# A change to a kernel

A Trainium2 kernel in Tile. Each change is traced through the code before it is run; then its result is given, and at the end why.

## The inputs

From the reference program:

~~~python
D_MODEL = 1024
BATCH = 1
SEQ = 512
DEPTH = 2
CHUNK = 64
Q_BLOCK = 128
HEAD_DIM = 64
D_MIX = D_MODEL
A_HEADS = 6
A_LEFT_CHUNKS = 8
A_REL_MAX = 128
A_NUM_REL = CHUNK + A_REL_MAX
B_HEADS = 5
IDX_HEADS = 8
IDX_DIM = 32
TOPK_MAX = 256
C_HEADS = 5
C_Q_RANK = 384
C_KV_RANK = 256
C_NOPE = 64
C_ROPE = 32
C_V = 64
D_FF = 2816
ROPE_THETA = 10000.0
EPS = 1e-6
NEG = -1e30
A_W = A_HEADS * HEAD_DIM
B_W = B_HEADS * HEAD_DIM
C_W = C_HEADS * C_V
IN_SIZES = (A_W, A_W, A_W, B_W, B_W, B_W, IDX_HEADS * IDX_DIM, IDX_DIM, IDX_HEADS,
            C_Q_RANK, C_KV_RANK, C_ROPE)
D_IN = 3 * A_W + 3 * B_W + IDX_HEADS * IDX_DIM + IDX_DIM + IDX_HEADS + C_Q_RANK + C_KV_RANK + C_ROPE
DEPTH_2 = 1
N_MEM = 256
FOX_HEADS = D_MODEL // HEAD_DIM
FOX_W = FOX_HEADS * HEAD_DIM
SB_HEADS = D_MODEL // HEAD_DIM
SB_W = SB_HEADS * HEAD_DIM
LRU_W = D_MODEL
LRU_BLOCKS = D_MODEL // HEAD_DIM
LRU_BW = LRU_W // LRU_BLOCKS
LRU_CONV = 4
LRU_C = 8.0
MEM_HEADS = 4
MEM_W = MEM_HEADS * MEM_HD
def setup_inputs(seed=0):
    out = dict(first_inputs(seed))
    for name, value in second_inputs(seed + 1).items():
        if name != "x":
            out[name + "_2"] = value
    return out
def setup_inputs(seed=0):
    import zlib
    import numpy as np
    out = dict(_drawn_inputs(seed))
    spreads = {}
    factors = {'ffn1_norm': 3.017,
     'mix_norm': 2.918,
     'a_rel_bias': 4.658,
     'c_q_norm': 8.0,
     'c_kv_norm': 8.0,
     'ffn2_norm': 3.848,
     'attn_norm_g_2': 6.161,
     'mem_norm_g_2': 8.0,
     'fox_q_norm_g_2': 8.0,
     'fox_k_norm_g_2': 8.0,
     'lru_conv_b_2': 4.781,
     'lru_b_a_2': 46.94,
     'lru_b_x_2': 40.879,
     'mem_q_norm_g_2': 8.0,
     'mem_k_norm_g_2': 8.0,
     'b_gate_2': 29.943,
     'ffn_norm_g_2': 14.202,
     'ffn_conv_b_2': 40.447}
    for name, (base, spread) in spreads.items():
        noise = np.random.default_rng([zlib.crc32(name.encode()), seed]).standard_normal(out[name].shape)
        drawn = base * np.exp(spread * noise) if base else spread * noise
        out[name] = __import__('jax').numpy.asarray(drawn.astype(out[name].dtype))
    for name, factor in factors.items():
        out[name] = (out[name] * factor).astype(out[name].dtype)
    return out
~~~

## The kernel

This version passes the check below. Parts that the changes do not touch are left out, as marked.

~~~python
import numpy as np
from contextlib import ExitStack
import concourse.bass as bass
import concourse.tile as tile
from concourse import mybir
import concourse._compat as _compat
def _warn_once_fixed(msg, *args, **kwargs):
    pass
_compat.warn_once_per_call_stack = _warn_once_fixed
_compat.log.warn_once_per_call_stack = _warn_once_fixed
FT = mybir.dt.float32
FR = mybir.dt.float32r
AF = mybir.ActivationFunctionType
OP = mybir.AluOpType
P = 128
S = 512
D = 1024
KD = 8
DFF = 2816
NF = 22
HALVES = ((0, 12), (12, 22))
DEPTH = 2
NEG = -1e30
EPS = 1e-6
A_H, B_H, C_H = 6, 5, 5
OFF = (0, 128, 384, 768)
YAT = ((0, 0), (0, 1), (1, 0), (3, 0), (3, 1), (1, 1), (2, 0), (2, 1))
BANKS = {"pd": 2, "pm": 1, "pa": 2, "pt": 2, "po": 1}
TBUFS = {"tiny": 3, "ta": 5, "t8": 1}
FBUFS = {"f": 4, "g": 2, "fa": 2}
SLOTS = {"hs": 8, "ys": 8, "qk": 4, "v": 4, "e": 2, "pt": 4}
PRM = {}
NPRM = 0
def _prm(name, n):
    global NPRM
    PRM[name] = NPRM
    NPRM += n
for _l in range(DEPTH):
    _prm(f"ffn1_{_l}", 8)
    _prm(f"mix_{_l}", 8)
    _prm(f"ffn2_{_l}", 8)
    _prm(f"cq_{_l}", 3)
    _prm(f"ckv_{_l}", 2)
_prm("final", 8)
for _n, _c in (("attn2", 8), ("memn", 8), ("ffnn2", 8), ("fqg", 1), ("fkg", 1), ("cw", 32), ("cb", 8), ("ba", 8),
               ("bx", 8), ("lam", 8), ("mqg", 2), ("mkg", 2), ("bg", 32), ("fcw", 66), ("fcb", 22), ("bf", 1)):
    _prm(_n, _c)
def _cols(W, cols):
    K = W.shape[0]
    return W[:, cols].reshape(K // P, P, len(cols)).transpose(1, 0, 2).reshape(P, -1)
def _tiles(W, n=P):
    K, N = W.shape
    return np.ascontiguousarray(
        W.reshape(K // P, P, N // n, n).transpose(2, 1, 0, 3).reshape(N // n, P, K // P * n))
def _down(W):
    out = []
    for a, b in HALVES:
        g = (b - a) // 2
        h = W[a * P:b * P].reshape(2, g, P, 8, P).transpose(3, 0, 2, 1, 4).reshape(16, P, g * P)
        out.append(np.ascontiguousarray(h))
    return out
def _rot_table(dim, rows):
    inv = (np.float32(10000.0) ** (-np.arange(0, dim, 2, dtype=np.float32) / np.float32(dim))).astype(np.float32)
    ang = (np.arange(S, dtype=np.float32)[None, :] * inv[:, None]).astype(np.float32)
    c, s = np.cos(ang).astype(np.float32), np.sin(ang).astype(np.float32)
    c = np.concatenate([c, c], 0)
    s = np.concatenate([-s, s], 0)
    r = rows // dim
    return np.tile(c, (r, 1)), np.tile(s, (r, 1))
def layout(i):
    i = {k: np.asarray(v) for k, v in i.items()}
    o = {}
    o["xT"] = np.ascontiguousarray(i["x"][0].T.reshape(KD, P, S))
    pc = []
    for l in range(DEPTH):
        for n in ("ffn1_norm", "mix_norm", "ffn2_norm", "c_q_norm", "c_kv_norm"):
            pc.append(i[n][l].reshape(-1, P).T)
    pc.append(i["final_norm"].reshape(-1, P).T)
    j = {k[:-2]: v[0] if k != "mem_2" else v for k, v in i.items() if k.endswith("_2")}
    for n in ("attn_norm_g", "mem_norm_g", "ffn_norm_g"):
        pc.append(j[n].reshape(-1, P).T)
    for n in ("fox_q_norm_g", "fox_k_norm_g"):
        pc.append(np.tile(j[n], 2)[:, None])
    pc.append(j["lru_conv_w"].reshape(32, P).T)
    for n in ("lru_conv_b", "lru_b_a", "lru_b_x", "lru_lambda", "mem_q_norm_g", "mem_k_norm_g"):
        pc.append(j[n].reshape(-1, P).T)
    pc.append(j["b_gate"].reshape(32, P).T)
    pc.append(j["ffn_conv_w"].reshape(66, P).T)
    pc.append(j["ffn_conv_b"].reshape(22, P).T)
    pc.append(np.concatenate([j["b_forget"], np.zeros(P - 16, np.float32)])[:, None])
    o["prm"] = np.ascontiguousarray(np.concatenate(pc, 1))
    o["memT"] = np.ascontiguousarray(j["mem"][0].T.reshape(KD, P, 256))
    w = j["w_in"]
    at = {"fq": 0, "fk": 1024, "fv": 2048, "ff": 3072, "lx": 3088, "lg": 4112, "sq": 5136, "sk": 6160, "sv": 7184,
          "mq": 8208}
    for n in ("fq", "fk", "lx", "lg", "sq", "sk", "mq"):
        o[f"w2{n}"] = _tiles(w[:, at[n]:at[n] + D])
    for n in ("fv", "sv"):
        v = w[:, at[n]:at[n] + D].reshape(2, 4, P, 4, 256).transpose(3, 0, 2, 1, 4).reshape(8, P, 1024)
        o[f"w2{n}"] = np.ascontiguousarray(v)
    o["w2ff"] = np.ascontiguousarray(_cols(w, np.arange(3072, 3088)))
    o["w2gt"] = _tiles(w[:, 9232:])
    for n in ("a", "x"):
        b = j[f"lru_w_{n}"].reshape(8, 2, 64, 64)
        z = np.zeros((8, P, P), np.float32)
        z[:, :64, :64] = b[:, 0]
        z[:, 64:, 64:] = b[:, 1]
        o[f"w2l{n}_"] = np.ascontiguousarray(z.transpose(1, 0, 2).reshape(P, 1024))
    o["w2mk"] = _tiles(j["w_mem_kv"][:, :D])
    o["w2mv"] = np.ascontiguousarray(
        j["w_mem_kv"][:, D:].reshape(4, 2, P, 2, 512).transpose(3, 0, 2, 1, 4).reshape(8, P, 1024))
    o["w2br"] = np.concatenate([_tiles(j["w_branch"][n]) for n in range(4)])
    o["w2o"] = _tiles(j["w_out"])
    o["w2ug"] = _tiles(j["w_up"][:, :DFF])
    o["w2uv"] = _tiles(j["w_up"][:, DFF:])
    o["w2da"], o["w2db"] = _down(j["w_down"])
    for l in range(DEPTH):
        for f in (1, 2):
            o[f"wg{f}_{l}"] = _tiles(i[f"ffn{f}_w_gate"][l])
            o[f"wu{f}_{l}"] = _tiles(i[f"ffn{f}_w_up"][l])
            o[f"wd{f}a_{l}"], o[f"wd{f}b_{l}"] = _down(i[f"ffn{f}_w_down"][l])
        w = i["w_in"][l]
        r32 = np.arange(32)
        sw = np.concatenate([r32[16:], r32[:16]])
        ar = np.arange
        tl = [ar(2112, 2240), ar(2240, 2368), np.concatenate([2368 + r32, 2368 + sw, 3048 + r32, np.tile(ar(2400, 2408), 4)])]
        tl += [ar(a, a + P) for a in (2408, 2536, 2664, 2792, 2920)]
        tl += [ar(a, a + P) for a in (0, 384, 128, 512, 256, 640)]
        tl += [ar(a, a + P) for a in (1152, 1472, 1280, 1600)] + [np.concatenate([ar(1408, 1472), ar(1728, 1792)])]
        o[f"win_{l}"] = np.ascontiguousarray(np.stack([_cols(w, t) for t in tl]))
        av = w[:, 768:1152].reshape(4, 2, P, 384).transpose(0, 2, 1, 3).reshape(4, P, 768)
        o[f"wav_{l}"] = np.ascontiguousarray(av)
        bv = w[:, 1792:2112].reshape(4, 2, P, 320).transpose(0, 2, 1, 3).reshape(4, P, 640)
        o[f"wbv_{l}"] = np.ascontiguousarray(bv)
        uq = i["c_w_uq"][l]
        hq = []
        for h in range(C_H):
            b = 96 * h
            hq.append(np.concatenate([ar(b, b + 64), b + 64 + r32, b + 64 + sw]))
        o[f"wuq_{l}"] = np.ascontiguousarray(np.stack([_cols(uq, t) for t in hq]))
        ukv = i["c_w_ukv"][l].reshape(256, C_H, 2, 64).transpose(0, 2, 1, 3).reshape(256, 2, 320)
        o[f"wukv_{l}"] = np.ascontiguousarray(ukv.reshape(2, P, 2, 320).transpose(2, 1, 0, 3).reshape(2, P, 640))
        o[f"wo_{l}"] = _tiles(i["w_out"][l])
        rel = np.clip(ar(P)[:, None] + 384 - ar(S)[None, :], -63, 128) + 63
        o[f"rel_{l}"] = np.ascontiguousarray(i["a_rel_bias"][l][:, rel])
    cb, sb = _rot_table(64, P)
    ci, si = _rot_table(32, P)
    c1, s1 = _rot_table(32, 32)
    o["tabs"] = np.stack([cb, sb, ci, si, np.concatenate([c1, s1, c1, s1], 0)])
    e = np.eye(32, dtype=np.float32)
    fold = np.zeros((P, P), np.float32)
    fold[0:32] = np.tile(e, (1, 4))
    fold[32:64] = np.tile(e, (1, 4))
    o["cst"] = np.ascontiguousarray(np.concatenate([np.eye(P, dtype=np.float32), fold], 1))
    return o
class Build:
    def __init__(self, ctx, tc, I):
        self.tc, self.nc, self.I = tc, tc.nc, I
        nc = self.nc
        e = ctx.enter_context
        self.hlp = e(tc.tile_pool(name="hlp", bufs=1))
        self.wp = e(tc.tile_pool(name="wp", bufs=3))
        self.xp = e(tc.tile_pool(name="xp", bufs=1))
        self.fp = e(tc.tile_pool(name="fp", bufs=7))
        self.sp = e(tc.tile_pool(name="sp", bufs=2))
        self.cp = e(tc.tile_pool(name="cp", bufs=1))
        self.np_ = e(tc.tile_pool(name="np_", bufs=1))
        self.tp = e(tc.tile_pool(name="tp", bufs=6))
        self.pp = e(tc.tile_pool(name="pp", bufs=1, space=bass.MemoryType.PSUM))
        self.dp = e(tc.tile_pool(name="dp", bufs=1, space=bass.MemoryType.DRAM))
        self.prm = self.cp.tile([P, NPRM], FT, name="prm")
        nc.sync.dma_start(self.prm, I["prm"])
        self.cst = self.cp.tile([P, 2 * P], FT, name="cst")
        nc.sync.dma_start(self.cst, I["cst"])
        self.ident = self.cst[:, :P]
        sm = self.cp.tile([P, 16], FT, name="sm")
# ... lines 177 to 182 left out
    def consts(self):
        nc = self.nc
        BF = mybir.dt.bfloat16
# ... lines 186 to 189 left out
        self.idb = c.tile([P, P], BF, name="idb")
# ... lines 191 to 194 left out
        self.chm = c.tile([P, P], BF, name="chm")
# ... lines 196 to 199 left out
        self.sbm = c.tile([P, P], BF, name="sbm")
# ... lines 201 to 204 left out
        self.fxm = c.tile([P, P], BF, name="fxm")
# ... lines 206 to 217 left out
    def hl(self, tag):
        return self.hlp.tile([P, 2, S], FR, name=tag, bufs=SLOTS[tag])
    def f(self, tag="f"):
        return self.fp.tile([P, S], FT, name=tag, bufs=FBUFS[tag])
    def mx(self):
        return self.xp.tile([P, S], FT, name="x", bufs=8)
    def ps(self, tag="pd"):
        return self.pp.tile([P, S], FT, name=tag, bufs=BANKS[tag])
    def tiny(self, n=1, tag="tiny"):
        t = self.tp.tile([P, 8], FT, name=tag, bufs=TBUFS[tag])
        return t[:, :n]
    def g(self, name, k=0):
        c = PRM[name] + k
        return self.prm[:, c:c + 1]
    def load_x(self, first):
        for k in range(KD):
            t = self.mx()
            self.nc.sync.dma_start(t, self.I["xT"][k])
            self.x.append(t)
            if first and k in (0, 2):
                self.early.append(self.weights(first.pop(0), D))
    def weights(self, ap, n):
        nc = self.nc
        raw = self.wp.tile([P, 1024], FT, name="raw", bufs=2)
        h = self.wp.tile([P, 1024], FR, name="wh", bufs=4)
        lo = self.wp.tile([P, 1024], FR, name="wl", bufs=4)
        nc.sync.dma_start(raw[:, :n], ap)
        nc.scalar.activation(h[:, :n], raw[:, :n], AF.Copy)
        self.wc += 1
        e = nc.vector if self.wc % 2 else nc.gpsimd
        e.tensor_sub(lo[:, :n], raw[:, :n], h[:, :n].bitcast(FT))
        return h, lo
    def split(self, dst, src, rows=slice(0, P), cols=slice(0, S), eng=None):
        nc = self.nc
        nc.scalar.activation(dst[rows, 0, cols], src, AF.Copy)
        (eng or nc.vector).tensor_sub(dst[rows, 1, cols], src, dst[rows, 0, cols].bitcast(FT))
    def mm3(self, out, wh, wl, xh, xl, start, stop):
        mm = self.nc.tensor.matmul
        mm(out, wh, xh, start=start, stop=False)
        mm(out, wh, xl, start=False, stop=False)
        mm(out, wl, xh, start=False, stop=stop)
    def proj(self, out, w, hs, off=0, m=P, stride=None, start=True, stop=True):
        wh, wl = w
        stride = stride or m
        n = len(hs)
        for k, h in enumerate(hs):
            c = slice(k * stride + off, k * stride + off + m)
            self.mm3(out, wh[:, c], wl[:, c], h[:, 0, :], h[:, 1, :], start and k == 0, stop and k == n - 1)
    def rstd(self, xs, d):
        acc = None
        for x in xs:
            acc = self.square(acc, x)
        pb, y = self.rstd_of(acc, d)
        rb = self.np_.tile([P, S], FT, name="rb", bufs=1)
        self.nc.scalar.activation(rb, pb, AF.Copy)
        return rb, y
    def square(self, acc, x):
        nc = self.nc
        q = self.f("g")[:, :x.shape[-1]]
        nc.scalar.activation(q, x, AF.Square)
        if acc is None:
            return q
        nc.gpsimd.tensor_add(acc, acc, q)
        return acc
    def rstd_of(self, acc, d):
        nc = self.nc
        pt = self.ps("pm")
        for t in range(4):
            nc.tensor.matmul(pt[:, t:t + 1], acc[:, t * P:(t + 1) * P], self.ones[:, 0:1], start=True, stop=True)
        m, y = self.tiny(4), self.np_.tile([P, 8], FT, name="rc", bufs=2)[:, :4]
        nc.vector.tensor_scalar(m, pt[:, 0:4], 1.0 / d, EPS, op0=OP.mult, op1=OP.add)
        self.rsqrt(y, m, 4)
        for t in range(4):
            nc.tensor.transpose(pt[:, t * P:(t + 1) * P], y[:, t:t + 1].to_broadcast([P, P]), self.ident)
        return pt, y
    def rsqrt(self, y, m, n):
        nc = self.nc
        e = self.tiny(n)
        nc.vector.memset(e, -0.5)
        nc.gpsimd.tensor_tensor(y, m, e, op=OP.pow)
        t = self.tiny(n)
        for _ in range(1):
            nc.vector.tensor_mul(t, y, y)
            nc.vector.tensor_mul(t, t, m)
            nc.vector.tensor_scalar(t, t, -0.5, 1.5, op0=OP.mult, op1=OP.add)
            nc.vector.tensor_mul(y, y, t)
    def scaled(self, x, g, tag="hs"):
        nc = self.nc
        t = self.hl(tag)
        nc.scalar.activation(t[:, 0, :], x, AF.Copy, scale=g)
        nc.vector.scalar_tensor_tensor(t[:, 1, :], x, g, t[:, 0, :].bitcast(FT), op0=OP.mult, op1=OP.subtract)
        return t
    def norm(self, name, spill=False):
        hs = [self.scaled(self.x[k], self.g(name, k)) for k in range(KD)]
        rb, rc = self.rstd(self.x, D)
        if spill:
            self.xd = self.dp.tile([KD, P, S], FT, name="xd", bufs=2)
            for k in range(KD):
                self.nc.sync.dma_start(self.xd[k], self.x[k])
        return hs, rb, rc
    def add_back(self, n, po):
        t = self.f("fa")
        self.nc.sync.dma_start(t, self.xd[n])
        self.x[n] = self.mx()
        self.nc.vector.tensor_add(self.x[n], t, po)
    def hidden_tag(self, n):
        return "ys" if n < 8 else "qk" if n < 12 else "v" if n < 16 else "e" if n < 18 else "pt"
    def ffn(self, f, l):
        nc, I = self.nc, self.I
        hs, rb, _ = self.norm(f"ffn{f}_{l}")
# ... lines 328 to 353 left out
    def head(self, q, k, rows, bias, v, sub, y, mask=None, tmp=None):
        nc = self.nc
        st = self.sp.tile([P, 1280], FT, name="st")
# ... lines 357 to 371 left out
    def stick(self, q, k, rows, v, sub, y, tmp):
        nc = self.nc
        st = self.sp.tile([P, 1280], FT, name="st")
# ... lines 375 to 388 left out
    def mix_values(self, st, v, sub, y, tmp):
        nc = self.nc
        po = self.ps("po")
        for j in range(4):
            pt = self.ps("pt")
            for i in range(j, 4):
                nc.tensor.transpose(pt[:, i * P:(i + 1) * P], st[:, OFF[i] + j * P:OFF[i] + (j + 1) * P], self.ident)
            w = self.hl("pt") if j != 3 else w1
            if j == 1:
                w1 = w
# ... lines 399 to 402 left out
    def packed(self, j):
        return slice(0, P) if j == 3 else slice(j * P, S)
    def vview(self, v):
        return v.rearrange("p a b -> p (a b)").rearrange("p (j h x d) -> p j h x d", j=4, h=2, x=2)
    def pv(self, po, v, j, sub, w, c, start, stop):
        va = v.rearrange("p a b -> p (a b)")
        o = j * 256 + sub * P
        b = self.packed(j)
        self.nc.tensor.matmul(po[:, c], va[:, o:o + P], w[:, 0, b], start=start, stop=False)
        self.nc.tensor.matmul(po[:, c], va[:, o:o + P], w[:, 1, b], start=False, stop=stop)
    def fold(self, po, y, tmp):
        t = self.f("fa") if tmp is None else tmp
        self.nc.scalar.activation(t[0:64], po[64:128], AF.Copy)
        self.nc.vector.tensor_add(y, po[0:64], t[0:64])
    def values(self, ps, vs, t, rc, heads, off=0):
        nc = self.nc
        for p, v in enumerate(vs):
            nh = min(2, heads - 2 * p)
            src = ps[:, off + p * P:off + p * P + nh * 64].rearrange("p (h d) -> p h d", d=64)
            vv = self.vview(v)
            nc.scalar.activation(vv[:, t, :nh, 0, :], src, AF.Copy, scale=rc)
            nc.vector.scalar_tensor_tensor(vv[:, t, :nh, 1, :], src, rc, self.vview(v.bitcast(FT))[:, t, :nh, 0, :],
                                           op0=OP.mult, op1=OP.subtract)
    def tokens(self, hs, ws, wn, kg, n, done, nt=4):
        K = len(hs)
        for t in range(nt):
            out = self.ps()
            c = slice(t * P, (t + 1) * P)
            for k in range(K):
                wh, wl = ws[k // kg]
                o = (k % kg) * wn
                self.mm3(out[:, :n], hs[k][:, 0, c], hs[k][:, 1, c], wh[:, o:o + n], wl[:, o:o + n],
                         k == 0, k == K - 1)
            done(t, out)
    def rope(self, ps, rb, scale, tab, r, rows=slice(0, P), tag="qk", src=None):
# ... lines 438 to 451 left out
    def plain(self, ps, rb, scale):
        nc = self.nc
        f = self.f()
        nc.vector.scalar_tensor_tensor(f, ps, scale, rb, op0=OP.mult, op1=OP.mult)
        t = self.hl("qk")
        self.split(t, f, eng=nc.gpsimd)
        return t
    def table(self, k):
        t = self.mx()
        self.nc.sync.dma_start(t, self.I["tabs"][k])
        return t
    def out_tile(self, y):
        t = self.hl("ys")
        self.split(t, y, eng=self.nc.gpsimd)
        return t
    def mix(self, l):
        nc, I = self.nc, self.I
        hs, rb, rc = self.norm(f"mix_{l}", spill=True)
        ci, si, tk = (self.table(k) for k in (2, 3, 4))
        win = I[f"win_{l}"]
        def tile_of(n):
            w = self.weights(win[n], D)
            ps = self.ps()
            self.proj(ps, w, hs)
            return ps
        yslots = {}
        def yout(head):
            t, s = divmod(head, 2)
            a, b = YAT[t]
            if a not in yslots:
                yslots[a] = self.hlp.tile([P, 2, S], FT, name="ys", bufs=SLOTS["ys"])
            return yslots[a][64 * s:64 * s + 64, b, :]
        qi = [self.rope(tile_of(n), rb, 1.0, (ci, si), 16, tag="pt") for n in range(2)]
        ps = tile_of(2)
        f, g, kr = self.f(), self.f("g"), self.mx()
        nc.vector.tensor_mul(f, ps, rb)
        nc.sync.dma_start(g[96:112], f[80:96])
        nc.sync.dma_start(g[112:128], f[64:80])
        pk, pw = self.ps("pm"), self.ps("pa")
        for t in range(4):
            nc.tensor.transpose(pw[:, 8 * t:8 * t + 8], f[96:104, t * P:(t + 1) * P], self.ident[96:104, 96:104])
        iw = self.np_.tile([P, 4, 16], FT, name="iw").rearrange("p a b -> p (a b)")
        nc.vector.tensor_scalar(iw[:, :32], pw[:, :32], 0.0625, None, op0=OP.mult)
        nc.vector.tensor_mul(f[0:96], f[0:96], tk[0:96])
        nc.tensor.matmul(pk, self.cst[:64, P:2 * P], f[:64], start=True, stop=True)
        ki = self.hl("pt")
        self.split(ki, pk)
        nc.gpsimd.tensor_mul(g[96:128], g[96:128], tk[96:128])
        nc.scalar.activation(g[64:96], g[96:128], AF.Copy)
        nc.gpsimd.tensor_add(kr[64:96], f[64:96], g[64:96])
        cq, ckv = [], []
        acc = None
        for n in range(3):
            f = self.f()
            nc.vector.tensor_mul(f, tile_of(3 + n), rb)
            cq.append(self.scaled(f, self.g(f"cq_{l}", n), "ys"))
            acc = self.square(acc, f)
        rq, _ = self.rstd_of(acc, 384)
        mq, rk = self.mx(), self.mx()
        nc.vector.tensor_scalar(mq[0:64], rq[0:64], 96.0 ** -0.5, None, op0=OP.mult)
        nc.vector.scalar_tensor_tensor(mq[64:128], rq[64:128], 96.0 ** -0.5, tk[64:128], op0=OP.mult, op1=OP.mult)
        acc = None
        for n in range(2):
            f = self.f()
            nc.vector.tensor_mul(f, tile_of(6 + n), rb)
            ckv.append(self.scaled(f, self.g(f"ckv_{l}", n), "ys"))
            acc = self.square(acc, f)
        pb, rkc = self.rstd_of(acc, 256)
        nc.scalar.activation(rk, pb, AF.Copy)
        sel = [None] + [self.mx() for _ in range(3)]
        def scores(i):
            n = (i + 1) * P
            t = slice(i * P, (i + 1) * P)
            sc = sel[i][:, :n]
            for h in range(8):
                r = slice(32 * (h % 4), 32 * (h % 4) + 32)
                q = qi[h // 4]
                ps = self.ps("pa")
                self.mm3(ps[:, :n], q[r, 0, t], q[r, 1, t], ki[r, 0, :n], ki[r, 1, :n], True, True)
                e = self.f("fa")
                nc.scalar.activation(e[:, :n], ps[:, :n], AF.Relu)
                if h:
                    nc.vector.scalar_tensor_tensor(sc, e[:, :n], iw[:, 8 * i + h:8 * i + h + 1], sc, op0=OP.mult, op1=OP.add)
                else:
                    nc.vector.tensor_scalar(sc, e[:, :n], iw[:, 8 * i + h:8 * i + h + 1], None, op0=OP.mult)
            nc.vector.memset(sc[0:64, n - 64:n], NEG)
        def topk():
            for i in range(1, 4):
                sc = sel[i][:, :(i + 1) * P]
                for _ in range(16):
                    m8 = self.tiny(8, "t8")
                    nc.vector.max(m8, sc)
                    nc.vector.match_replace(sc, m8, sc, -3e38)
                    yield
                nc.vector.tensor_scalar(sc, sc, -2e38, NEG, op0=OP.is_gt, op1=OP.mult)
        rounds = topk()
        def some(n):
            for _ in range(n):
                next(rounds, None)
        for i in range(1, 4):
            scores(i)
        wa = [self.weights(I[f"wav_{l}"][g], 768) for g in range(4)]
        av = [self.hl("v") for _ in range(3)]
        self.tokens(hs, wa, 384, 2, 384, lambda t, p: self.values(p, av, t, rc[:, t:t + 1], A_H))
        wkn = wv = cv = None
        def chunked(p):
            q = self.plain(tile_of(8 + 2 * p), rb, 0.125)
            k = self.plain(tile_of(9 + 2 * p), rb, 1.0)
            for s in range(2):
                bt = self.mx()
                nc.sync.dma_start(bt, I[f"rel_{l}"][2 * p + s])
                nc.gpsimd.memset(bt[0:64, 448:512], NEG)
                self.head(q, k, slice(64 * s, 64 * s + 64), lambda i: bt[:, S - (i + 1) * P:], av[p], s, yout(2 * p + s))
        kn = {}
        def latent(h):
            p, s = divmod(h, 2)
            if p not in kn:
                m = P if p < 2 else 64
                kn[p] = self.ps()
                self.proj(kn[p][:m], wkn, ckv, off=p * P, m=m, stride=320)
            k = self.hl("qk")
            f = self.f()
            a = slice(64 * s, 64 * s + 64)
            nc.vector.tensor_mul(f[0:64], kn[p][a], rk[a])
            nc.sync.dma_start(f[64:96], kr[64:96])
            self.split(k, f[0:96], rows=slice(0, 96), eng=nc.gpsimd)
            w = self.weights(I[f"wuq_{l}"][h], 384)
            pq = self.ps()
            self.proj(pq, w, cq)
            f, g = self.f(), self.f("g")
            nc.vector.tensor_mul(f, pq, mq)
            nc.scalar.activation(g[64:96], f[96:128], AF.Copy)
            nc.vector.tensor_add(f[64:96], f[64:96], g[64:96])
            q = self.hl("qk")
            self.split(q, f[0:96], rows=slice(0, 96), eng=nc.gpsimd)
            self.head(q, k, slice(0, 96), lambda i: self.zero.to_broadcast([P, (i + 1) * P]), cv[p], s, yout(11 + h),
                      mask=self.chm)
        def sparse(p):
            r = slice(0, P if p < 2 else 64)
            psq = tile_of(14 + 2 * p)
            q = self.rope(psq, rb, 0.125, (cb, sb), 32, r)
            if p < 2:
                k = self.rope(tile_of(15 + 2 * p), rb, 1.0, (cb, sb), 32, r)
            else:
                k = self.rope(psq, rb, 1.0, (cb, sb), 32, r, src=slice(64, 128))
            for s in range(2 if p < 2 else 1):
                self.head(q, k, slice(64 * s, 64 * s + 64),
                          lambda i: sel[i][:, :(i + 1) * P] if i else self.zero.to_broadcast([P, P]),
                          bv[p], s, yout(6 + 2 * p + s), mask=lambda i: None if i else self.chm)
        chunked(0)
        some(4)
        wkn = self.weights(I[f"wukv_{l}"][0], 640)
        wv = self.weights(I[f"wukv_{l}"][1], 640)
        cv = [self.hl("v"), self.hl("e"), self.hl("e")]
        self.tokens(ckv, [wv], 320, 2, 320, lambda t, p: self.values(p, cv, t, rkc[:, t:t + 1], C_H))
        chunked(1)
        some(8)
        chunked(2)
        some(8)
        for h in range(C_H):
            latent(h)
            some(8 if h < 4 else 48)
        cb, sb = self.table(0), self.table(1)
        wb = [self.weights(I[f"wbv_{l}"][g], 640) for g in range(4)]
        bv = [self.hl("v") for _ in range(3)]
        self.tokens(hs, wb, 320, 2, 320, lambda t, p: self.values(p, bv, t, rc[:, t:t + 1], B_H))
        for p in range(3):
            sparse(p)
        ys = [self.hl("hs") for _ in range(KD)]
        order = (0, 1, 2, 6, 7, 3, 4, 5)
        for k in order:
            a, b = YAT[k]
            self.split(ys[k], yslots[a][:, b, :])
        po = {}
        w = {}
        def part(n, ks):
            if n not in po:
                w[n] = self.weights(I[f"wo_{l}"][n], D)
                po[n] = self.ps("pa" if n == 2 else "pd")
            for k in ks:
                c = slice(k * P, (k + 1) * P)
                self.mm3(po[n], w[n][0][:, c], w[n][1][:, c], ys[k][:, 0, :], ys[k][:, 1, :], k == 0, k == 5)
        for n in range(3):
            part(n, order[:-1])
        for n in range(3):
            part(n, order[-1:])
            self.add_back(n, po[n])
        for n in range(3, KD):
            part(n, order)
            self.add_back(n, po[n])
    def final_norm(self):
        nc = self.nc
        gfa = self.prm[:, PRM["attn2"]:PRM["attn2"] + 8]
        nc.vector.tensor_mul(gfa, gfa, self.prm[:, PRM["final"]:PRM["final"] + 8])
        hs, a1, a2 = [], None, None
        for k in range(KD):
            hs.append(self.scaled(self.x[k], gfa[:, k:k + 1]))
            a1 = self.square(a1, self.x[k])
            q = self.f()
            nc.scalar.activation(q, self.x[k], AF.Square, scale=self.g("final", k))
            if k:
                nc.vector.tensor_add(a2, a2, q)
            else:
                a2 = q
        pt = self.ps("pm")
        for t in range(4):
            c = slice(t * P, (t + 1) * P)
            nc.tensor.matmul(pt[:, t:t + 1], a1[:, c], self.ones[:, 0:1], start=True, stop=True)
            nc.tensor.matmul(pt[:, 4 + t:5 + t], a2[:, c], self.ones[:, 0:1], start=True, stop=True)
        m, y = self.tiny(8), self.np_.tile([P, 8], FT, name="rc", bufs=2)
        nc.vector.tensor_scalar(m[:, 0:4], pt[:, 0:4], 1.0 / D, EPS, op0=OP.mult, op1=OP.add)
        nc.vector.tensor_scalar(m[:, 4:8], pt[:, 4:8], 1.0 / D, None, op0=OP.mult)
        nc.vector.scalar_tensor_tensor(m[:, 4:8], m[:, 0:4], EPS, m[:, 4:8], op0=OP.mult, op1=OP.add)
        self.rsqrt(y, m, 8)
        rb = self.np_.tile([P, S], FT, name="rb", bufs=1)
        for t in range(4):
            nc.tensor.transpose(pt[:, t * P:(t + 1) * P], y[:, 4 + t:5 + t].to_broadcast([P, P]), self.ident)
        nc.scalar.activation(rb, pt, AF.Copy)
        pt, r1 = self.ps("pm"), self.f()
        for t in range(4):
            nc.tensor.transpose(pt[:, t * P:(t + 1) * P], y[:, t:t + 1].to_broadcast([P, P]), self.ident)
        nc.scalar.activation(r1, pt, AF.Copy)
        self.xd = self.dp.tile([KD, P, S], FT, name="xd", bufs=2)
        for k in range(KD):
            nc.vector.scalar_tensor_tensor(self.x[k], self.x[k], self.g("final", k), r1, op0=OP.mult, op1=OP.mult)
            nc.sync.dma_start(self.xd[k], self.x[k])
        return hs, rb, y[:, 4:8]
    def col_rms(self, fs, sel, d, n):
        acc = None
        for f in fs:
            acc = self.square(acc, f)
        return self.col_sum_rms(acc, sel, d, n)
    def col_sum_rms(self, acc, sel, d, n, bank="pm"):
        nc = self.nc
        nt = acc.shape[-1] // P
        pt = self.pb = self.ps(bank)
        for t in range(nt):
            nc.tensor.matmul(pt[:, n * t:n * t + n], acc[:, t * P:(t + 1) * P], sel, start=True, stop=True)
        m, y = self.tiny(nt * n), self.np_.tile([P, 8], FT, name="cr", bufs=2)[:, :nt * n]
        nc.vector.tensor_scalar(m, pt[:, :nt * n], 1.0 / d, EPS, op0=OP.mult, op1=OP.add)
        self.rsqrt(y, m, nt * n)
        return y
    def col_bcast(self, y, n, nt=4):
        nc = self.nc
        pb = self.pb
        if n > 1:
            w = self.f("fa")
            nc.vector.tensor_copy(w.rearrange("p (a d) -> p a d", d=P // n)[:, :nt * n],
                                  y.unsqueeze(2).to_broadcast([P, nt * n, P // n]))
        for t in range(nt):
            src = w[:, t * P:(t + 1) * P] if n > 1 else y[:, t:t + 1].to_broadcast([P, P])
            nc.tensor.transpose(pb[:, t * P:(t + 1) * P], src, self.ident)
        return pb
    def qknorm(self, ps, rb, gain):
        nc = self.nc
        f = self.f()
        nc.vector.tensor_mul(f, ps, rb)
        y = self.col_rms([f], self.bones, 64, 2)
        pb = self.col_bcast(y, 2)
        nc.vector.scalar_tensor_tensor(f, pb, gain, f, op0=OP.mult, op1=OP.mult)
        t = self.hl("qk")
        self.split(t, f, eng=nc.gpsimd)
        return t
    def vgroup(self, hs, name, grp, rc):
        w = [self.weights(self.I[name][2 * grp + q], 1024) for q in range(2)]
        vs = [self.hl("v") for _ in range(2)]
        self.tokens(hs, w, 256, 4, 256, lambda t, p: self.values(p, vs, t, rc[:, t:t + 1], 4))
        return vs
    def branch(self, n, ys, hs, rb, last=False):
        nc, I = self.nc, self.I
        for d in range(KD):
            w = self.weights(I["w2gt"][8 * n + d], D)
            pg = self.ps()
            self.proj(pg, w, hs)
            t = self.f()
            nc.vector.tensor_mul(t, pg, rb)
            nc.scalar.activation(t, t, AF.Sigmoid, bias=self.g("bg", 8 * n + d))
            w = self.weights(I["w2br"][8 * n + d], D)
            pb = self.ps()
            self.proj(pb, w, ys)
            nc.vector.tensor_mul(t, pb, t)
            if self.started:
                m = self.f("g")
                nc.sync.dma_start(m, self.md[d])
                nc.gpsimd.tensor_add(t, t, m)
            if last:
                z = self.hl("qk" if d < 4 else "pt")
                self.split(z, t)
                self.ms.append(z)
            else:
                nc.sync.dma_start(self.md[d], t)
        self.started = True
    def conv(self, out, x, taps, b):
        nc = self.nc
        n = len(taps)
        nc.vector.tensor_scalar(out, x, taps[n - 1], b, op0=OP.mult, op1=OP.add)
        for d in range(1, n):
            nc.vector.scalar_tensor_tensor(out[:, d:], x[:, :S - d], taps[n - 1 - d], out[:, d:],
                                           op0=OP.mult, op1=OP.add)
    def fox(self, hs, rb, rc):
        nc, I = self.nc, self.I
# ... lines 753 to 769 left out
        dc = self.dp.tile([16, S], FT, name="dc")
        nc.sync.dma_start(dc, cum)
        rings = {n: [self.mx() for _ in range(2)] for n in ("bt", "fb", "y", "fold")}
        fq = self.np_.tile([P, 4, 16], FT, name="iw")
        nc.scalar.activation(fq.rearrange("p a b -> p (a b)"), pq[:, :64], AF.Copy)
        ys = []
# ... lines 776 to 789 left out
                def bias(i):
                    t = rings["bt"][i % 2]
                    n = (i + 1) * P
                    nc.gpsimd.tensor_scalar(t[:, :n], fb[:, :n], -1.0, fq[:, i, h:h + 1], op0=OP.mult, op1=OP.add)
                    return t[:, :n]
# ... lines 795 to 798 left out
    def lru(self, hs, rb, rc):
        nc, I = self.nc, self.I
        wa = self.weights(I["w2la_"], D)
        wx = self.weights(I["w2lx_"], D)
        ys = []
        for d0 in range(0, KD, 2):
            xcs = self.sp.tile([P, 1280], FT, name="st")
# ... lines 806 to 851 left out
        self.branch(1, ys, hs, rb)
    def sb(self, hs, rb, rc):
        nc, I = self.nc, self.I
        rings = {n: [self.mx() for _ in range(2)] for n in ("y", "fold")}
        ys = []
        for p in range(8):
# ... lines 858 to 866 left out
            for s in range(2):
                self.stick(qk[0], qk[1], slice(64 * s, 64 * s + 64), vs[p % 2], s, y[64 * s:64 * s + 64],
                           rings["fold"][s])
            ys.append(self.out_tile(y))
        self.branch(2, ys, hs, rb, last=True)
    def memnorm(self):
        nc, I = self.nc, self.I
        M = 256
        hs, acc = [], None
        for k in range(0, KD, 2):
            x = self.f("fa")
            nc.sync.dma_start(x.rearrange("p (a b) -> p a b", a=2), I["memT"][k:k + 2].rearrange("a p b -> p a b"))
            t = self.hl("qk")
            for a in range(2):
                o = slice(a * M, a * M + M)
                g = self.g("memn", k + a)
                nc.scalar.activation(t[:, 0, o], x[:, o], AF.Copy, scale=g)
                nc.vector.scalar_tensor_tensor(t[:, 1, o], x[:, o], g, t[:, 0, o].bitcast(FT),
                                               op0=OP.mult, op1=OP.subtract)
                hs.append(t[:, :, o])
            if k == 0:
                qs = self.sp.tile([P, 1280], FT, name="st")
                acc = qs[:, :S]
                nc.scalar.activation(acc, x, AF.Square)
            else:
                nc.scalar.activation(qs[:, S:2 * S], x, AF.Square)
                nc.gpsimd.tensor_add(acc, acc, qs[:, S:2 * S])
        nc.gpsimd.tensor_add(acc[:, :M], acc[:, :M], acc[:, M:])
        y = self.col_sum_rms(acc[:, :M], self.ones[:, 0:1], D, 1, "po")
        pb = self.col_bcast(y, 1, 2)
        rb = self.f("fa")
        nc.scalar.activation(rb[:, :M], pb[:, :M], AF.Copy)
        return hs, rb, y
    def memkv(self, hs, rb, y):
        nc, I = self.nc, self.I
        M = 256
        mk = []
        for h in range(4):
            fs = []
            for d in range(2):
                w = self.weights(I["w2mk"][2 * h + d], D)
                ps = self.ps()
                self.proj(ps[:, :M], w, hs)
                f = self.f()[:, :M]
                nc.vector.tensor_mul(f, ps[:, :M], rb[:, :M])
                fs.append(f)
            qs = self.sp.tile([P, 1280], FT, name="st")
            nc.scalar.activation(qs[:, :M], fs[0], AF.Square)
            nc.scalar.activation(qs[:, M:2 * M], fs[1], AF.Square)
            nc.vector.tensor_add(qs[:, :M], qs[:, :M], qs[:, M:2 * M])
            yk = self.col_sum_rms(qs[:, :M], self.ones[:, 0:1], 256, 1, "po")
            pb = self.col_bcast(yk, 1, 2)
            t = self.hl("v")
            for d in range(2):
                nc.vector.scalar_tensor_tensor(fs[d], pb[:, :M], self.g("mkg", d), fs[d], op0=OP.mult, op1=OP.mult)
                self.split(t, fs[d], cols=slice(d * M, d * M + M))
            mk.append(t)
        mv = []
        for c in range(2):
            ws = [self.weights(I["w2mv"][4 * c + g], 1024) for g in range(4)]
            ps = [self.ps() for _ in range(2)]
            for k in range(KD):
                wh, wl = ws[k // 2]
                o = slice((k % 2) * 512, (k % 2) * 512 + 512)
                for t in range(2):
                    a = slice(t * P, (t + 1) * P)
                    self.mm3(ps[t], hs[k][:, 0, a], hs[k][:, 1, a], wh[:, o], wl[:, o], k == 0, k == KD - 1)
            row = []
            for t in range(2):
                v = self.hl("pt" if c == 0 else "e")
                nc.scalar.activation(v[:, 0, :], ps[t], AF.Copy, scale=y[:, t:t + 1])
                nc.vector.scalar_tensor_tensor(v[:, 1, :], ps[t], y[:, t:t + 1], v[:, 0, :].bitcast(FT),
                                               op0=OP.mult, op1=OP.subtract)
                row.append(v)
            mv.append(row)
        self.mk, self.mv = mk, mv
    def mem(self, hs, rb, rc):
        nc, I = self.nc, self.I
        M = 256
        ys = []
        for h in range(4):
            fs = []
            for d in range(2):
                w = self.weights(I["w2mq"][2 * h + d], D)
                ps = self.ps()
                self.proj(ps, w, hs)
                f = self.f()
                nc.vector.tensor_mul(f, ps, rb)
                fs.append(f)
            yq = self.col_rms(fs, self.ones[:, 0:1], 256, 1)
            pb = self.col_bcast(yq, 1)
            qs = []
            for d in range(2):
                nc.vector.scalar_tensor_tensor(fs[d], pb, self.gq8[:, 1 + d:2 + d], fs[d], op0=OP.mult, op1=OP.mult)
                t = self.hl("qk")
                self.split(t, fs[d], eng=nc.gpsimd)
                qs.append(t)
            st = self.sp.tile([P, 1280], FT, name="st")
            for i in range(4):
                ps = self.ps("pa")
                t = slice(i * P, (i + 1) * P)
                for d in range(2):
                    o = slice(d * M, d * M + M)
                    k = self.mk[h]
                    self.mm3(ps[:, :M], qs[d][:, 0, t], qs[d][:, 1, t], k[:, 0, o], k[:, 1, o], d == 0, d == 1)
                mn, sm = self.tiny(1, "ta"), self.tiny(1, "ta")
                nc.vector.tensor_reduce(mn, ps[:, :M], axis=mybir.AxisListType.X, op=OP.min)
                c = slice(i * M, i * M + M)
                nc.scalar.activation(st[:, c], ps[:, :M], AF.Exp, bias=mn, scale=-1.0, accum_out=sm)
                nc.vector.reciprocal(sm, sm)
                nc.gpsimd.tensor_scalar(st[:, c], st[:, c], sm, 0.0, op0=OP.mult, op1=OP.add)
            W = []
            for t in range(2):
                pt = self.ps("pt")
                for i in range(4):
                    nc.tensor.transpose(pt[:, i * P:(i + 1) * P], st[:, i * M + t * P:i * M + (t + 1) * P], self.ident)
                w = self.hl("pt")
                self.split(w, pt)
                W.append(w)
            for d in range(2):
                po = self.ps("po")
                o = (h % 2) * M + d * P
                for t in range(2):
                    v = self.mv[h // 2][t]
                    self.mm3(po, v[:, 0, o:o + P], v[:, 1, o:o + P], W[t][:, 0, :], W[t][:, 1, :], t == 0, t == 1)
                y = self.hl("ys")
                self.split(y, po)
                ys.append(y)
        self.branch(3, ys, hs, rb)
    def block2(self, which="mem,fox,lru,sb", norm=False):
        nc = self.nc
        which = which.split(",")
        self.started, self.ms = False, []
        self.md = self.dp.tile([KD, P, S], FT, name="md")
        if norm:
            hs, rb, rc = self.final_norm()
        else:
            hs, rb, rc = self.norm("attn2", spill=True)
        if "mem" in which:
            self.memkv(*self.memnorm())
        for n in which:
            getattr(self, n)(hs, rb, rc)
        po, w = {}, {}
        def part(n, ks):
            if n not in po:
                w[n] = self.weights(self.I["w2o"][n], D)
                po[n] = self.ps("pa" if n in (2, 3) else "pd")
            for k in ks:
                c = slice(k * P, (k + 1) * P)
                self.mm3(po[n], w[n][0][:, c], w[n][1][:, c], self.ms[k][:, 0, :], self.ms[k][:, 1, :], k == 0, k == 7)
        for n in range(3):
            part(n, range(7))
        for n in range(KD):
            part(n, range(7, 8) if n < 3 else range(8))
            self.add_back(n, po[n])
    def ffn2(self):
        nc, I = self.nc, self.I
        hs, rb, _ = self.norm("ffnn2")
        for half, (a, b) in enumerate(HALVES):
            hid = []
            for n in range(a, b):
                wg = self.weights(I["w2ug"][n], D)
                pg = self.ps()
                self.proj(pg, wg, hs)
                wu = self.weights(I["w2uv"][n], D)
                pu = self.ps("pa")
                self.proj(pu, wu, hs)
                ga, s, u = self.f(), self.f("g"), self.f()
                nc.vector.tensor_mul(s, pg, rb)
# ... lines 1036 to 1043 left out
            kg = (b - a) // 2
            wd = I["w2da" if half == 0 else "w2db"]
            for n in range(KD):
                po = self.ps()
                for q in range(2):
                    w = self.weights(wd[2 * n + q], kg * P)
                    self.proj(po, w, hid[q * kg:(q + 1) * kg], start=q == 0, stop=q == 1)
                nc.vector.tensor_add(self.x[n], self.x[n], po)
FULL = (("ffn", 1, 0), ("mix", 0), ("ffn", 2, 0), ("ffn", 1, 1), ("mix", 1), ("ffn", 2, 1), ("block2", "mem,fox,lru,sb", True),
        ("ffn2",))
def body(ctx, tc, I, O, stages=FULL):
    b = Build(ctx, tc, I)
    b.load_x([I["wg1_0"][0], I["wu1_0"][0]] if stages[0] == ("ffn", 1, 0) else [])
    b.consts()
    for st in stages:
        getattr(b, st[0])(*st[1:])
    for k in range(KD):
        tc.nc.sync.dma_start(O["out"][k], b.x[k])
def kernel(**inputs):
# ... lines 1063 to 1065 left out
    arrays, I = {}, {}
    for name, a in layout(inputs).items():
        arrays[f"in_{name}_dram"] = a
        I[name] = nc.dram_tensor(f"in_{name}_dram", a.shape, FT, kind="ExternalInput").ap()
    O = {"out": nc.dram_tensor("out_0_dram", (KD, P, S), FT, kind="ExternalOutput").ap()}
# ... lines 1071 to 1073 left out
    r = run_bass_kernel_spmd(nc, [arrays], core_ids=[0])
    return np.ascontiguousarray(r.results[0]["out_0_dram"].reshape(D, S).T[None])
~~~

## The check

Each version is built for the chip and then run in the instruction-level simulator with its race detector on. The run must end, and the outputs must be finite and agree with the reference within bounds. A version can fail by a data race, a semaphore race, a deadlock, NaN or inf, wrong values, a read of memory that it has not written, or a refusal by the build. The simulator fills memory that was never written with NaN and refuses most reads of bytes that still belong to an earlier tile. Tile gives a tile its slot at its first write; tiles of one tag take their slots in the order in which the code first writes them, while other ready work may be reordered; a deadlock over slots is found when the kernel is built.

## Change 1, to the kernel above

~~~diff
--- before.py
+++ after.py
@@ -139,7 +139,8 @@
             hq.append(np.concatenate([ar(b, b + 64), b + 64 + r32, b + 64 + sw]))
         o[f"wuq_{l}"] = np.ascontiguousarray(np.stack([_cols(uq, t) for t in hq]))
         ukv = i["c_w_ukv"][l].reshape(256, C_H, 2, 64).transpose(0, 2, 1, 3).reshape(256, 2, 320)
-        o[f"wukv_{l}"] = np.ascontiguousarray(ukv.reshape(2, P, 2, 320).transpose(2, 1, 0, 3).reshape(2, P, 640))
+        o[f"wuv_{l}"] = np.ascontiguousarray(_cols(ukv[:, 1], ar(320)))
+        o[f"wuk_{l}"] = np.ascontiguousarray(np.stack([_cols(ukv[:, 0], ar(a, a + P) % 320) for a in (0, 128, 256)]))
         o[f"wo_{l}"] = _tiles(i["w_out"][l])
         rel = np.clip(ar(P)[:, None] + 384 - ar(S)[None, :], -63, 128) + 63
         o[f"rel_{l}"] = np.ascontiguousarray(i["a_rel_bias"][l][:, rel])
@@ -499,25 +500,6 @@
         nc.gpsimd.tensor_mul(g[96:128], g[96:128], tk[96:128])
         nc.scalar.activation(g[64:96], g[96:128], AF.Copy)
         nc.gpsimd.tensor_add(kr[64:96], f[64:96], g[64:96])
-        cq, ckv = [], []
-        acc = None
-        for n in range(3):
-            f = self.f()
-            nc.vector.tensor_mul(f, tile_of(3 + n), rb)
-            cq.append(self.scaled(f, self.g(f"cq_{l}", n), "ys"))
-            acc = self.square(acc, f)
-        rq, _ = self.rstd_of(acc, 384)
-        mq, rk = self.mx(), self.mx()
-        nc.vector.tensor_scalar(mq[0:64], rq[0:64], 96.0 ** -0.5, None, op0=OP.mult)
-        nc.vector.scalar_tensor_tensor(mq[64:128], rq[64:128], 96.0 ** -0.5, tk[64:128], op0=OP.mult, op1=OP.mult)
-        acc = None
-        for n in range(2):
-            f = self.f()
-            nc.vector.tensor_mul(f, tile_of(6 + n), rb)
-            ckv.append(self.scaled(f, self.g(f"ckv_{l}", n), "ys"))
-            acc = self.square(acc, f)
-        pb, rkc = self.rstd_of(acc, 256)
-        nc.scalar.activation(rk, pb, AF.Copy)
         sel = [None] + [self.mx() for _ in range(3)]
         def scores(i):
             n = (i + 1) * P
@@ -550,10 +532,28 @@
                 next(rounds, None)
         for i in range(1, 4):
             scores(i)
+        cq, ckv = [], []
+        acc = None
+        for n in range(3):
+            f = self.f()
+            nc.vector.tensor_mul(f, tile_of(3 + n), rb)
+            cq.append(self.scaled(f, self.g(f"cq_{l}", n), "ys"))
+            acc = self.square(acc, f)
+        rq, _ = self.rstd_of(acc, 384)
+        mq, rk = self.mx(), self.mx()
+        nc.vector.tensor_scalar(mq[0:64], rq[0:64], 96.0 ** -0.5, None, op0=OP.mult)
+        nc.vector.scalar_tensor_tensor(mq[64:128], rq[64:128], 96.0 ** -0.5, tk[64:128], op0=OP.mult, op1=OP.mult)
+        acc = None
+        for n in range(2):
+            f = self.f()
+            nc.vector.tensor_mul(f, tile_of(6 + n), rb)
+            ckv.append(self.scaled(f, self.g(f"ckv_{l}", n), "ys"))
+            acc = self.square(acc, f)
+        pb, rkc = self.rstd_of(acc, 256)
+        nc.scalar.activation(rk, pb, AF.Copy)
         wa = [self.weights(I[f"wav_{l}"][g], 768) for g in range(4)]
         av = [self.hl("v") for _ in range(3)]
         self.tokens(hs, wa, 384, 2, 384, lambda t, p: self.values(p, av, t, rc[:, t:t + 1], A_H))
-        wkn = wv = cv = None
         def chunked(p):
             q = self.plain(tile_of(8 + 2 * p), rb, 0.125)
             k = self.plain(tile_of(9 + 2 * p), rb, 1.0)
@@ -567,8 +567,9 @@
             p, s = divmod(h, 2)
             if p not in kn:
                 m = P if p < 2 else 64
+                wkn = self.weights(I[f"wuk_{l}"][p], 256)
                 kn[p] = self.ps()
-                self.proj(kn[p][:m], wkn, ckv, off=p * P, m=m, stride=320)
+                self.proj(kn[p][:m], wkn, ckv, m=m, stride=P)
             k = self.hl("qk")
             f = self.f()
             a = slice(64 * s, 64 * s + 64)
@@ -600,21 +601,27 @@
                           bv[p], s, yout(6 + 2 * p + s), mask=lambda i: None if i else self.chm)
         chunked(0)
         some(4)
-        wkn = self.weights(I[f"wukv_{l}"][0], 640)
-        wv = self.weights(I[f"wukv_{l}"][1], 640)
+        wv = self.weights(I[f"wuv_{l}"], 640)
         cv = [self.hl("v"), self.hl("e"), self.hl("e")]
         self.tokens(ckv, [wv], 320, 2, 320, lambda t, p: self.values(p, cv, t, rkc[:, t:t + 1], C_H))
+        latent(0)
+        some(4)
+        latent(1)
+        some(4)
         chunked(1)
         some(8)
-        chunked(2)
-        some(8)
-        for h in range(C_H):
-            latent(h)
-            some(8 if h < 4 else 48)
-        cb, sb = self.table(0), self.table(1)
         wb = [self.weights(I[f"wbv_{l}"][g], 640) for g in range(4)]
         bv = [self.hl("v") for _ in range(3)]
         self.tokens(hs, wb, 320, 2, 320, lambda t, p: self.values(p, bv, t, rc[:, t:t + 1], B_H))
+        latent(2)
+        some(6)
+        latent(3)
+        some(6)
+        chunked(2)
+        some(8)
+        latent(4)
+        some(48)
+        cb, sb = self.table(0), self.table(1)
         for p in range(3):
             sparse(p)
         ys = [self.hl("hs") for _ in range(KD)]
@@ -998,12 +1005,14 @@
         which = which.split(",")
         self.started, self.ms = False, []
         self.md = self.dp.tile([KD, P, S], FT, name="md")
+        if "mem" in which:
+            mn = self.memnorm()
         if norm:
             hs, rb, rc = self.final_norm()
         else:
             hs, rb, rc = self.norm("attn2", spill=True)
         if "mem" in which:
-            self.memkv(*self.memnorm())
+            self.memkv(*mn)
         for n in which:
             getattr(self, n)(hs, rb, rc)
         po, w = {}, {}
~~~

### Trace

1. The diff, hunk by hunk.
 - `layout`: `wukv_{l}` is replaced by `wuv_{l}` and a stack of three, `wuk_{l}`.
 - `mix`: the `cq`/`ckv`/`mq`/`rk` block moves from before `sel` to after `scores` (tags `f`, `g`, `ys`, `x`, `rc`, `tiny`, `raw`, `wh`, `wl`; PSUM `pd`, `pm`). `wkn = wv = cv = None` goes.
 - `latent`: loads its own `wkn` of 256 columns and projects with `stride=P` (tags `raw`, `wh`, `wl`; PSUM `pd`).
 - The phase order: latents are interleaved with `chunked`, and `wb`/`bv` come before `chunked(2)` (tags `v`, `e`, `ys`, `x`, `qk`, among others).
 - `block2`: `memnorm` runs before `final_norm` (tags `fa`, `qk`, `st`, `cr`, `tiny`; PSUM `po`).

2. Layout. `ukv` is (256, 2, 320), with index 0 the keys and 1 the values. `_cols(ukv[:, 1], ar(320))` gives (2,128,320) → (128, 2, 320) → [128, 640], the same bytes as the old `wukv[1]`. `tokens(ckv, [wv], 320, 2, 320, ...)` reads offsets 0 and 320, which fits.
 For the keys each entry is [128, 256]. With a = 256 the indices are 256..319 and then 0..63 through `% 320`. `ar` is bound earlier in the same loop body. `weights(..., 256)` fills `wh[:, :256]`; `proj(kn[p][:m], wkn, ckv, m=m, stride=P)` reads 0:128 and 128:256 for p = 0 and 1, and 0:64 and 128:192 for p = 2, where m = 64. Those last are key columns 256..319, head 4. No unwritten column is read, and no printed line still uses `wukv`.

3. Names. `wkn` is now local to `latent`, assigned and used inside the same `if`. `cv` is read through the closure; `cv = [...]` runs before `latent(0)`. `cb, sb` are assigned before `sparse`. All bindings precede their uses.

4. Does the moved block break the `x` ring of 8? First writes now run ci, si, tk, kr, sel1, sel2, sel3, mq, rk. ci and si are last read by the two `rope` calls for `qi`, which come earlier. That leaves tk, kr, three sel, mq and rk: 7 of 8. tk's last reader is the `mq[64:128]` line, so from then on 6 are held and two slots remain for `bt`. `cb, sb` need two slots after `latent(4)`, when kr, mq and rk also fall free. The ring suffices.

5. Do `scores` read anything now unwritten? They use `qi`, `ki` and `iw`, all written above. `pm` has one bank: `pk` is consumed by `split(ki, pk)`; then `rq` by the two `mq` lines; then the `ckv` one by `rk`. The order on `pm` is unchanged.
 Tag `rc` has 2 slots: norm's `rc` (held until the `wb` tokens), then the `cq` column vector (dead after its transposes), then `rkc`, which takes that slot. Tag `g` has 2: the running `acc` and one square.

6. Tag `v` has 4 slots and is the suspicious place: `bv` is written before `chunked(2)`, which still reads `av[2]`. Does `bv[2]` wait for a reader that stands later?
 First writes are av0, av1, av2, cv0, bv0, bv1, bv2. By the `wb` tokens, `chunked(0)` has ended av0 and `chunked(1)` has ended av1. `cv[p]` with `p = h // 2` means cv[0] serves heads 0 and 1 only, and both `latent(0)` and `latent(1)` now stand before the `wb` line. So three of four slots fall free through readers that all precede bv in the code; av2 alone stays held. Slots come from a free pool, not a fixed rotation, so bv2 does not need av2's slot. cv[1] and cv[2] are in `e`, with two slots and no other claimant in `mix`. No cycle forms.

7. Tag `ys`, 8 slots. cq and ckv take 5. `chunked(0)` opens a = 0; `latent(0)` writes head 11, t = 5, `YAT[5] = (1, 1)`, opening a = 1; `latent(1)` writes head 12, t = 6, opening a = 2. That makes 8. `chunked(1)` uses a = 0, `latent(2)` and `latent(3)` (heads 13, 14) a = 2, `chunked(2)` (heads 4, 5) a = 1, `latent(4)` (head 15) a = 2. a = 3 opens only in `sparse`, after `latent(4)` has made the last use of cq and ckv. Every half is still written: heads 0–15 each occur once before the final `split`s.

8. PSUM `pd`, two banks. `kn[0]` lives from `latent(0)` to the first reads of `latent(1)`. Between them only `pq` of `latent(0)` takes a `pd` bank; `some(4)` takes none. In `latent(1)` `kn[0]` is read before its own `pq`. `kn[1]` spans `latent(2)` and `latent(3)` with only `some(6)` between; `kn[2]` stays inside `latent(4)`. Had `chunked` or the `wb` tokens stood inside such a pair, `kn` would have left one bank, but they do not.

9. Weight slots (`wh`, `wl`: 4 each). The `wb` tokens need all four at once. `wkn` of p = 0, every `wuq`, `wv` and the `tile_of` weights are consumed by matmuls earlier in the code. The old long-held `wkn` no longer exists. `latent` holds at most two.

10. `topk` rounds. There are 48 yields, and a 49th `next` runs the last `tensor_scalar`. The counts are 4+4+4+8+6+6+8 = 40, then `some(48)`, so the generator ends before `sparse` reads `sel`.

11. `block2`. `memnorm` leaves its four `qk` tiles, `rb` in one of two `fa` slots, and `y` in one of two `cr` slots live across `final_norm`. `final_norm` takes `hs`, `g` (a1 plus one), `f`, `tiny`, `rc`, `rb`, `pm` and a DRAM tile; it touches no `qk`, `fa` or `cr`.
 `tiny` has 3 slots: each of the two functions uses m, e, t, finished before the next. `self.pb` is set in `memnorm` and read by its own `col_bcast`; `final_norm` does not set it. `final_norm` rewrites the `attn2` columns of `prm`, while `memnorm` reads the `memn` columns, which are others.
 `memkv` then takes `cr` for `yk`, one at a time, beside the held `y`: 2 of 2, as its `y[:, t:t + 1]` reads come last. `memkv(*mn)` receives `hs, rb, y` in order. Earlier holders of `qk` and `fa` are in stages before `block2`; `ffn` is left out in part, but its tiles precede either order alike.

12. Engines and hazards. No new kind of instruction appears; operands keep their memories, and GpSimd still touches no PSUM (the Trainium skill rules that out). Within the printed lines Tile derives the waits from the moved accesses. The bodies of `head`, `mix_values` and `rope` are left out in part, and their arguments keep the same kinds and shapes.

13. Weighing. The riskiest new access is the first write of `bv[2]` while `av[2]` is still awaited by `chunked(2)`. It is closed by `p, s = divmod(h, 2)` together with `latent(0)` and `latent(1)` placed before `wb`, which frees cv[0]'s slot. `ys` is full at exactly 8 without exceeding it. The arithmetic is unchanged apart from layout. The remaining doubt is slot behaviour in the unseen lines. The forecast is a pass.

Verdict before the run: it passes the check (chance of passing: 88 in 100).

### Result

The version passed the check.

## Why change 1 passed

A near version deadlocked:

~~~text
DeadlockException: Deadlock detected!
Tile hs_5642 (needed by I-5650, InstActivation from kernel.py::252) is waiting for a slot of tag 'hs' (without tag= or offset=, a tile's tag is its name) of pool 'hlp' (bufs=8); all of that tag's slots are held by hs_2566, hs_2569, hs_2572, hs_2575, hs_2578, hs_2581, hs_2584, hs_2587.
Tile wh_4211 (needed by I-4214, InstActivation from kernel.py::245) is waiting for a slot of tag 'wh' (without tag= or offset=, a tile's tag is its name) of pool 'wp' (bufs=4); all of that tag's slots are held by wh_3610, wh_4193, wh_4199, wh_4205.
[cut]
~~~

From that version to this one:

~~~diff
--- before.py
+++ after.py
@@ -140,5 +140,6 @@
         o[f"wuq_{l}"] = np.ascontiguousarray(np.stack([_cols(uq, t) for t in hq]))
         ukv = i["c_w_ukv"][l].reshape(256, C_H, 2, 64).transpose(0, 2, 1, 3).reshape(256, 2, 320)
-        o[f"wukv_{l}"] = np.ascontiguousarray(ukv.reshape(2, P, 2, 320).transpose(2, 1, 0, 3).reshape(2, P, 640))
+        o[f"wuv_{l}"] = np.ascontiguousarray(_cols(ukv[:, 1], ar(320)))
+        o[f"wuk_{l}"] = np.ascontiguousarray(np.stack([_cols(ukv[:, 0], ar(a, a + P) % 320) for a in (0, 128, 256)]))
         o[f"wo_{l}"] = _tiles(i["w_out"][l])
         rel = np.clip(ar(P)[:, None] + 384 - ar(S)[None, :], -63, 128) + 63
@@ -554,5 +555,4 @@
         av = [self.hl("v") for _ in range(3)]
         self.tokens(hs, wa, 384, 2, 384, lambda t, p: self.values(p, av, t, rc[:, t:t + 1], A_H))
-        wkn = wv = cv = None
         def chunked(p):
             q = self.plain(tile_of(8 + 2 * p), rb, 0.125)
@@ -568,6 +568,7 @@
             if p not in kn:
                 m = P if p < 2 else 64
+                wkn = self.weights(I[f"wuk_{l}"][p], 256)
                 kn[p] = self.ps()
-                self.proj(kn[p][:m], wkn, ckv, off=p * P, m=m, stride=320)
+                self.proj(kn[p][:m], wkn, ckv, m=m, stride=P)
             k = self.hl("qk")
             f = self.f()
@@ -601,6 +602,5 @@
         chunked(0)
         some(4)
-        wkn = self.weights(I[f"wukv_{l}"][0], 640)
-        wv = self.weights(I[f"wukv_{l}"][1], 640)
+        wv = self.weights(I[f"wuv_{l}"], 640)
         cv = [self.hl("v"), self.hl("e"), self.hl("e")]
         self.tokens(ckv, [wv], 320, 2, 320, lambda t, p: self.values(p, cv, t, rkc[:, t:t + 1], C_H))
~~~

The tightest place is the `wh` ring: `wp` gives it 4 slots, and `wb = [self.weights(I[f"wbv_{l}"][g], 640) for g in range(4)]` needs all four before its `tokens` can finish, because the contraction runs over every group.

In the near version `wkn = self.weights(I[f"wukv_{l}"][0], 640)` was loaded once, and its last reader was the projection of `kn[2]` in `latent(4)`, which the code places after the `wb` tokens. The message shows `wh_4211` waiting while `wh_3610`, `wh_4193`, `wh_4199` and `wh_4205` hold the slots: likely `wkn` and three of the `wb` tiles, since it names no source for the holders. `wkn` could not be freed before the tokens, and the tokens could not finish without the fourth tile. The `hs_5642` wait is likely the consequence.

The passing version puts `wkn = self.weights(I[f"wuk_{l}"][p], 256)` inside `if p not in kn`, so each copy is consumed by the `proj` beside it. At `wb` no such tile is pending, and the four fit.

The older kernel's order protected it: `wb` stood after `latent(4)`, when `wkn` was dead. The deciding rule, that a tile waits for a free slot of its tag, comes from the message and the code.

The trace in hindsight. Step 9 decided it: the `wb` tokens need all four `wh` slots and "The old long-held `wkn` no longer exists", which is the near version's fault. Step 13 named `bv[2]` as the riskiest write; the near run points to `wh` instead, though the `v` count in step 6 holds. Recounted and correct: `x` at 7 of 8 (step 4), `ys` at exactly 8 (step 7), 40 rounds before `some(48)` (step 10), `cr` at 2 of 2 (step 11). Step 9's "every `wuq`" is too wide: only those of `latent(0)` and `latent(1)` are consumed before `wb`, and the others are loaded after its tokens. Steps 8, 11 and 12 lean on bodies left out in part (`head`, `ffn`); the pass settles their slot doubts for this build, while behaviour on a chip is not run.

To carry over. When a reordering moves a group load that fills a whole tag ring, check every earlier tile of that tag whose last reader now stands after the group's consumer; loading such a tile next to its use removes the cycle.
